# Gated delta-rule and softmax attention layer with routed expert feed-forward

A Trainium2 kernel in Tile, and a series of changes to it. Each change is traced through the code, then its result is given.

The kernel normalises 256 tokens, projects them through `w_in` in 56 `P` steps, runs a chunked gated delta rule beside softmax attention, projects both through `w_out` in eight `W` steps, and routes the result to 32 experts. Each raw weight tile arrives by DMA from the sync queue, and four `S` steps split it into a high and a low part in a pair of `whl` buffers, so that three matmuls per product keep precision. The steps are functions, many of them generators, and `default_order` lists the order in which they are emitted. Eight PSUM banks and several SBUF scratch buffers are passed around by `Ring.take` and `Ring.give`, while the slabs `B0` to `B10` are reused through overlapping views. The accesses to each tile, in program order, decide which instruction waits for which.

## The inputs

The reference program's inputs, by name, type and shape:

~~~text
x: float32 [1, 256, 1024]
attn_norm: float32 [1, 1024]
w_in: float32 [1, 1024, 3592]
conv_w: float32 [1, 4, 1536]
A_log: float32 [1, 4]
dt_bias: float32 [1, 4]
gdn_norm: float32 [1, 128]
w_out: float32 [1, 1024, 1024]
ffn_norm: float32 [1, 1024]
w_group: float32 [1, 1024, 4]
w_router: float32 [1, 1024, 32]
w_gate: float32 [1, 4, 8, 1024, 256]
w_up: float32 [1, 4, 8, 1024, 256]
w_down: float32 [1, 4, 8, 256, 1024]
final_norm: float32 [1024]
~~~

## The kernel

This version passes the check below. Parts that the changes do not touch are left out, as marked.

~~~python
from collections import deque
from contextlib import ExitStack
import concourse.bass as bass
import concourse.tile as tile
from concourse import mybir
from concourse._compat import with_exitstack
from concourse.masks import make_identity
FP32 = mybir.dt.float32
F32R = mybir.dt.float32r
BF16 = mybir.dt.bfloat16
I32 = mybir.dt.int32
AF = mybir.ActivationFunctionType
ALU = mybir.AluOpType
AX = mybir.AxisListType
ENG = mybir.EngineType
MANUAL = {ENG.PE, ENG.SP, ENG.DVE, ENG.Activation, ENG.Pool}
P = 128
T = 256
D = 1024
KC = D // P
NEG = -1e30
CAP = 32
NE = 32
FF = 256
EG = 4
NG = NE // EG
LAST = ((0, 512), (512, 256), (768, 256))
LASTU = ((0, 4), (4, 2), (6, 2))
GROUPS = (("gk", 2048), ("gv", 2560), ("gq", 1536), ("mq", 0), ("mk", 512), ("mv", 1024), ("gz", 3072))
NPIECE = 8 * len(GROUPS)
NSPLIT = NPIECE + 16
WORDER = (4, 5, 6, 7, 0, 1, 2, 3)
LA = 4
SCRATCH = 1024
def default_order():
# ... lines 36 to 38 left out
    def piece(n=1):
        for _ in range(n):
            while s[0] <= min(p[0] + LA, NSPLIT - 1):
                o.append(f"S{s[0]}*")
                s[0] += 1
            o.append(f"P{p[0]}*")
            p[0] += 1
            if bgq:
                o.append(bgq.pop(0))
            if p[0] % 8 == 0:
                g = GROUPS[p[0] // 8 - 1][0]
                n_ = {"gk": 4, "gv": 4, "gq": 4, "gz": 4, "mq": 2, "mk": 2, "mv": 2}[g]
                bgq.extend(f"{g}.{j}*" for j in range(n_))
                if len(bgq) and p[0] >= NPIECE:
                    o.extend(bgq)
                    bgq.clear()
    bgq = []
    def a(*n):
        for x in n:
            x += "*"
            while x in bgq:
                o.append(bgq.pop(0))
            if x not in o:
                o.append(x)
    a("X.d0", "X.d1", "X.d2", "X.d3", "X.sq", "X.tr0", "X.tr1", "X.prm", "X.d4", "X.d5", "X.d6", "S0", "S1", "X.rs", "X.bc")
    s[0] = 2
    a(*[f"X.h{c}" for c in range(KC)], *[f"S{i}" for i in range(2, 5)])
    s[0] = 5
    a(*[f"X.t{c}" for c in range(4)])
    piece(2)
    a("G.ab", "G.abT", "C.a")
    piece(1)
    a("G.ch")
    piece(5)
    a("G.cum")
    piece(1)
    a("G.tr", "G.dar", "C.b")
    piece(4)
    a("gk.3", "K.tr", "K.sq", "K.kk", "KN0", "KN1")
    piece(2)
    a("K.rs", "C.c", "G.dt", "K.A")
    piece(2)
    a("I0.a")
    piece(1)
    a("I0.b", "gv.3")
    for sl in range(1, 6):
        a(f"I{sl}.a")
        a(f"I{sl}.b")
        piece(1)
        a(f"I{sl}.c", f"I{sl}.d")
        if sl in (3, 4):
            a(f"VN{sl - 3}")
        piece(1)
    a("E0", "E1")
    a("C.d", "gq.3", "Q.gd", "Q.kk")
    for n in range(4):
        if n:
            a(f"p{n}")
            piece(1)
# ... lines 98 to 101 left out
        if n == 1:
            a("Q.rs")
        if n == 2:
            a("ON0")
# ... lines 106 to 123 left out
    for i in range(8):
        while s[0] < min(NPIECE + 2 * i + 2 + LA, NSPLIT):
            o.append(f"S{s[0]}*")
            s[0] += 1
        if i == 2:
            a("pv0", "pv1", "pv2", "pv3")
        o.append(f"W{i}*")
    a("X2.0", "X2.1", "X2.2", "X2.3", "R.lg")
    o.remove("R.lg*")
    o.extend(["R.lg"] * 4)
    a("R.t00")
    o.append("R.lg*")
    a("R.t01", "R.t10", "R.t11", "R.s00", "R.s01", "R.s10", "R.s11", "R.c00", "R.c01", "R.c10", "R.c11", "R.rt", "R.rs")
    return o
ORDER = None
# ... lines 139 to 146 left out
):
    cfg = cfg or {}
    nc = tc.nc
    V, S, G, PE = nc.vector, nc.scalar, nc.gpsimd, nc.tensor
    slab = ctx.enter_context(tc.tile_pool(name="slab", bufs=1))
    def view(t, off, *dims):
        n = 1
        for d in dims:
            n *= d
        v = t[:, off:off + n]
        if len(dims) == 1:
            return v
        names = "abcde"[:len(dims)]
        return v.rearrange(f"p ({' '.join(names)}) -> p {' '.join(names)}", **{k: d for k, d in zip(names[1:], dims[1:])})
    class Store:
        def __init__(self, name, n):
            self.t, self.at, self.n = slab.tile([P, n], FP32, name=name, tag=name), 0, n
        def __call__(self, *dims, dt=FP32):
            n = 1
            for d in dims:
                n *= d
            w = n if dt != BF16 else n // 2
            a = self.at
            self.at += w
            assert self.at <= self.n, (self.at, self.n)
            return view(self.t, a, *dims) if dt == FP32 else view(self.t.bitcast(dt), a * n // w, *dims)
    K1, K2, K3 = (Store(f"K{i}", 2048) for i in (1, 2, 3))
    LATE = Store("late", 480)
    psum = ctx.enter_context(tc.tile_pool(name="psum", bufs=1, space=bass.MemoryType.PSUM))
    ctx.enter_context(tc.manual_schedule(engines=MANUAL))
    def dump(name, ap):
        if dbg and name in dbg:
            nc.gpsimd.dma_start(out=dbg[name], in_=ap)
    class Ring:
        def __init__(self, name, tiles):
            self.name, self.q, self.all = name, deque(tiles), list(tiles)
        def ix(self, t):
            return next(i for i, u in enumerate(self.all) if u is t)
        def take(self):
            assert self.q, "no free buffer"
            if trace is not None:
                trace.append(("take", self.name, self.ix(self.q[0])))
            return self.q.popleft()
        def give(self, *ts):
            if trace is not None:
                for t in ts:
                    trace.append(("give", self.name, self.ix(t)))
            self.q.extend(ts)
    trace = cfg.get("trace")
    banks = Ring("bank", [psum.tile([P, 512], FP32, name=f"bank{i}") for i in range(8)])
    t1x = [K1(T) for _ in range(2)]
    t1k = Ring("t1k", [slab.tile([P, T], FP32, name=f"t1k{i}", tag=f"t1k{i}") for i in range(4)] + t1x)
    t2k = Ring("t2k", [K1(512) for _ in range(3)])
    bank = banks.take
    def slab8(name, dt=FP32):
        return slab.tile([P, 2048], dt, name=name, tag=name)
    B0, B1, B2, B3, B4, B5, B6, B7, B8, B9, B10 = (slab8(f"B{i}") for i in range(11))
    RING = [slab8(f"RG{i}") for i in range(3)]
    EXTRA = [slab8(f"EX{i}") for i in range(2)]
    f32r = {}
    def slabr(name, *dims):
        t = slab.tile([P, *dims], F32R, name=name, tag=name)
        return t
    hH = slabr("hH", KC, T)
    hL = slabr("hL", KC, T)
    NW = 4
    whl = [slabr(f"whl{i}", 2048) for i in range(NW)]
    mixA, mixB = slabr("mixA", 2, 4, T), slabr("mixB", 2, 4, T)
    xnat = [view(B0, tt * D, D) for tt in range(2)]
    xT = view(B1, 0, KC, T)
    hT = view(B2, 0, KC, T)
    TU = view(B0, 0, 2, 8, 64)
    kdec = [view(B2, tt * 512, 4, P) for tt in range(2)]
    on = [view(B2, 1024 + tt * 512, 4, P) for tt in range(2)]
    KQ = view(B3, 0, 2, 4, T)
    vT = view(B4, 0, 4, T)
    gate = view(B4, 0, 4, T)
    qdT = view(B4, 1024, 4, T)
    uv = [view(B5, tt * 512, 4, P) for tt in range(2)]
    Sst = view(B5, 1024, 4, P)
    Sg = view(B5, 1536, 4, P)
    DS = view(B6, 0, 8, 64)
    DT = view(B6, 512, 8, 64)
    A = view(B6, 1024, 8, 64)
    QKT = view(B6, 1536, 8, 64)
    Bv = [view(B7, tt * 512, 4, P) for tt in range(2)]
    vz = [None, view(B7, 1024, 8, 64), view(B7, 1536, 8, 64), view(B10, 1024, 8, 64), view(B10, 1536, 8, 64), view(B9, 1536, 8, 64)]
    mqT = view(B8, 0, 4, T)
    mkT = view(B8, 1024, 4, T)
    mv = view(B9, 0, 2, 512)
    PTs = [view(t, o_, 2, 3, P) for t, o_ in ((B10, 0), (B10, 768), (B9, 1024))]
    PT2 = [t[:, hh, 0:2, :] for t in PTs for hh in range(2)] + [view(B10, 1536 + hh * T, 2, P) for hh in range(2)]
    PT1 = [t[:, hh, 2, :] for t in PTs for hh in range(2)] + [view(B9, 1792 + hh * P, P) for hh in range(2)]
    x2T = view(B2, 0, KC, T)
    x2 = [view(B4, tt * D, KC, P) for tt in range(2)]
    xeT = view(B2, 0, KC, P)
    yes = view(B2, 1024, D)
    x0 = x[0]
    out0 = out[0]
    win = w_in[0].rearrange("(p c) n -> p c n", c=KC)
    for tt in range(2):
        nc.sync.dma_start(out=xnat[tt], in_=x0[tt * P:(tt + 1) * P, :])
    raw = {}
    NT = 2 * len(GROUPS) + 4
    def load_tile(i):
        t = RING[i % 3]
        if i < 2 * len(GROUPS):
            c0, hh = GROUPS[i // 2][1], i % 2
            v = view(t, 0, 4, 512)
            for k in range(2 if i == 0 else 1):
                ks = slice(2 * k, 2 * k + 2) if i == 0 else slice(0, 4)
                nc.sync.dma_start(out=v[:, ks, :], in_=win[:, hh * 4 + ks.start:hh * 4 + ks.stop, c0:c0 + 512])
        else:
            e = WORDER[2 * (i - 2 * len(GROUPS))] // 2
            nc.sync.dma_start(out=view(t, 0, 2, D), in_=w_out[0, e * 256:(e + 1) * 256, :].rearrange("(c p) n -> p c n", p=P))
        raw[i] = t
    anT = K2(KC)
    nc.sync.dma_start(out=anT, in_=attn_norm[0].rearrange("(p c) -> p c", c=KC))
    prm = K2(P)[0:49]
    nc.sync.dma_start(out=prm[0:48, :], in_=conv_w[0].rearrange("k (j p) -> (k j) p", p=P))
    nc.sync.dma_start(out=prm[48:49, :], in_=gdn_norm)
    load_tile(0)
    load_tile(1)
    wab = K2(KC, 32)
    V.memset(wab, 0.0)
    nc.sync.dma_start(out=wab[:, :, 0:8], in_=win[:, :, 3584:3592])
    dtb = K2(4)
    nc.sync.dma_start(out=dtb, in_=dt_bias[0].partition_broadcast(P))
    alog = K2(4)
    nc.sync.dma_start(out=alog, in_=A_log[0].partition_broadcast(P))
    load_tile(2)
    ffnT = LATE(KC)
    fnT = LATE(KC)
    nc.sync.dma_start(out=fnT, in_=final_norm.rearrange("(p c) -> p c", c=KC))
    nc.sync.dma_start(out=ffnT, in_=ffn_norm[0].rearrange("(p c) -> p c", c=KC))
    wr = K3(KC, 64)
    nc.sync.dma_start(out=wr[:, :, 0:4], in_=w_group[0].rearrange("(p c) g -> p c g", c=KC))
    nc.sync.dma_start(out=wr[:, :, 4:36], in_=w_router[0].rearrange("(p c) g -> p c g", c=KC))
    warm = t2k.q[0][:, 0:T]
    V.memset(warm, 0.0)
    ident = LATE(P)
    make_identity(nc, ident)
    ones = LATE(P)
# ... lines 290 to 299 left out
    def rsqrt_steps(dst, v, n, sml=None):
        sml = sml or K3
        vh = sml(n)
        yi = sml(n, dt=I32)
        tq = sml(n)
        ya = sml(n)
# ... lines 306 to 320 left out
    def inter(*chains):
        chains = list(chains)
        while chains:
            chains = [ch for ch in chains if next(ch, 0) is None]
            if chains:
                yield
    def run(*chains):
        for _ in inter(*chains):
            pass
    tri = K2(P)
    triS = K3(P)
# ... lines 332 to 337 left out
    iotaC = LATE(CAP)
    amask = K3(P, dt=BF16)
    identb = K3(P, dt=BF16)
    ltm = K3(8, 8)
    def consts_a():
        G.tensor_tensor(out=identc, in0=ident[:, 0:64], in1=ident[:, 64:128], op=ALU.add)
        yield
# ... lines 345 to 353 left out
        yield
    def consts_b():
        ij = t1k.take()
        pi = t1k.take()
# ... lines 358 to 366 left out
        xrf = ij[:, 64:128]
        V.tensor_copy(out=xrf, in_=ij_)
        yield
        ge = t2k.take()
        gev = view(ge, 0, 7, 64)
        for i in range(7):
            G.tensor_scalar(out=gev[:, i, :], in0=xrf, scalar1=float(1 << i), scalar2=None, op0=ALU.is_ge)
            yield
        G.tensor_tensor(out=lm, in0=gev[:, 0:6, :], in1=gev[:, 1:7, :], op=ALU.subtract)
        yield
        t1k.give(ij, pi)
        t2k.give(ge)
    def consts_c():
        for s in range(1, 6):
            G.memset(vz[s], 0.0)
            yield
    def consts_d():
        G.tensor_scalar(out=triS, in0=ident, scalar1=1024.0, scalar2=None, op0=ALU.mult)
        yield
        t = t1k.take()
        G.affine_select(out=t[:, 0:P], in_=ones, pattern=[[1, P]], compare_op=ALU.is_gt, fill=0.0, base=0, channel_multiplier=-1)
        yield
        G.tensor_tensor(out=triS, in0=triS, in1=t[:, 0:P], op=ALU.add)
        yield
        t1k.give(t)
        G.iota(iotaC, pattern=[[1, CAP]], base=1024, channel_multiplier=0, allow_small_or_imprecise_dtypes=True)
        yield
        G.tensor_copy(out=identb, in_=ident)
        yield
        t = t1k.take()
        G.memset(t[:, 0:P], 0.0)
        yield
        G.affine_select(out=t[:, 0:P], in_=t[:, 0:P], pattern=[[-1, P]], compare_op=ALU.is_ge, fill=NEG, base=0, channel_multiplier=1)
        yield
        G.tensor_copy(out=amask, in_=t[:, 0:P])
        yield
        t1k.give(t)
        G.memset(ltm, 1.0)
        yield
        G.affine_select(out=ltm, in_=ltm, pattern=[[1, 8], [-1, 8]], compare_op=ALU.is_gt, fill=0.0, base=0, channel_multiplier=0)
        yield
        G.memset(wr[:, :, 36:64], 0.0)
        yield
        G.tensor_tensor(out=wr, in0=wr, in1=ffnT.unsqueeze(2).broadcast_to([P, KC, 64]), op=ALU.mult)
        yield
    steps = {}
    def step(name):
        def deco(f):
            steps[name] = f
            return f
        return deco
    st = {}
    done = set()
    def need(*names):
        for n in names:
            pass
    steps["C.a"], steps["C.b"], steps["C.c"], steps["C.d"] = consts_a, consts_b, consts_c, consts_d
    ssq = K2(5)
    rstd = K2(2)
    prT = K2(49)
    gn_col = K3(1)
    for i in range(40):
        steps[f"X.d{i}"] = lambda: dummies(1)
    @step("X.sq")
    def _():
        junk = view(B3, 0, 2, D)
        S.activation(out=junk[:, 0, :], in_=xnat[0], func=AF.Square, accum_out=ssq[:, 0:1])
        yield
        V.scalar_tensor_tensor(out=junk[:, 1, 0:512], in0=xnat[1][:, 0:512], scalar=1.0, in1=xnat[1][:, 0:512], op0=ALU.mult, op1=ALU.mult, accum_out=ssq[:, 1:2])
        yield
        S.activation(out=junk[:, 1, 512:D], in_=xnat[1][:, 512:D], func=AF.Square, accum_out=ssq[:, 2:3])
    def xtr(tt):
        def go():
            if tt == 0:
                st["xb"] = [bank() for _ in range(4)]
            xv = xnat[tt].rearrange("t (p c) -> t c p", c=KC)
            for c in range(KC):
                o_ = (c % 2) * T + tt * P
                PE.transpose(out=st["xb"][c // 2][:, o_:o_ + P], in_=xv[:, c, :], identity=ident)
                if c % 2 and c < KC - 1:
                    yield
        return go
    steps["X.tr0"], steps["X.tr1"] = xtr(0), xtr(1)
    @step("X.prm")
    def _():
# ... lines 452 to 457 left out
        banks.give(ps)
    @step("X.rs")
    def _():
        V.tensor_scalar(out=ssq[:, 3:4], in0=ssq[:, 0:1], scalar1=1.0 / D, scalar2=1e-6, op0=ALU.mult, op1=ALU.add)
# ... lines 462 to 481 left out
        def go():
            V.scalar_tensor_tensor(out=hT[:, c, :], in0=st["xb"][c // 2][:, (c % 2) * T:(c % 2 + 1) * T], scalar=anT[:, c:c + 1], in1=st["rsS"], op0=ALU.mult, op1=ALU.mult)
            st["xhn"] = st.get("xhn", 0) + 1
            if st["xhn"] == KC:
                t1k.give(st["rsS"])
            yield
            S.copy(out=hH[:, c, :], in_=hT[:, c, :])
            yield
            G.tensor_tensor(out=hL[:, c, :], in0=hT[:, c, :], in1=hH[:, c, :].bitcast(FP32), op=ALU.subtract)
        return go
    def xcopy(b):
        def go():
            need(f"X.h{2 * b}", f"X.h{2 * b + 1}")
            S.copy(out=xT[:, 2 * b:2 * b + 2, :], in_=st["xb"][b].rearrange("p (c t) -> p c t", c=2))
            banks.give(st["xb"][b])
        return go
    for c in range(KC):
        steps[f"X.h{c}"] = xh(c)
    for b in range(4):
        steps[f"X.t{b}"] = xcopy(b)
    for i in range(2):
        steps[f"E{i}"] = lambda i=i: load_expert(EXTRA[i])
    wgf = w_gate[0].rearrange("g e d f -> (g e) d f")
    wuf = w_up[0].rearrange("g e d f -> (g e) d f")
    wdf = w_down[0].rearrange("g e f d -> (g e) f d")
    ETILES = []
# ... lines 508 to 510 left out
    EW = {}
    enext = [0]
    slabs_free = deque()
    def load_expert(t):
        if enext[0] >= len(ETILES):
            slabs_free.append(t)
            return
        grp, kind, q = ETILES[enext[0]]
        enext[0] += 1
        e = grp * EG + q
        if kind < 2:
            a = view(t, 0, KC, FF)
            src = (wgf, wuf)[kind][e].rearrange("(p c) f -> p c f", c=KC)
            if grp == NG - 1 and kind == 1:
                for ci, (c0, w) in enumerate(LASTU):
                    late.append((a[:, c0:c0 + w, :], src[:, c0:c0 + w, :], ci))
                if q == EG - 1:
                    for a_, s_, ci in sorted(late, key=lambda z: z[2]):
                        nc.sync.dma_start(out=a_, in_=s_)
                    late.clear()
            else:
                nc.sync.dma_start(out=a, in_=src)
        else:
            a = view(t, 0, 2, D)
            src = wdf[e].rearrange("(c p) n -> p c n", p=P)
            if grp == NG - 1:
                for ci, (c0, w) in enumerate(LAST):
                    late.append((a[:, :, c0:c0 + w], src[:, :, c0:c0 + w], ci))
                if q == EG - 1:
                    for a_, s_, ci in sorted(late, key=lambda z: z[2]):
                        nc.sync.dma_start(out=a_, in_=s_)
            else:
                nc.sync.dma_start(out=a, in_=src)
        EW[grp, kind, q] = (a, t)
    late = []
    def retag(name):
        return slab.tile([P, 2048], FP32, name=name, tag=name)
    splits = {}
    def split(i):
        def go():
            if i % 4 == 0:
                splits[i // 4] = [whl[(i // 2 + k) % NW] for k in range(2)]
            hi, lo = splits[i // 4]
            t = raw[i // 4]
            if i < NPIECE:
                k = i % 4
                src = view(t, 0, 4, 512)[:, k, :]
                hv, lv = (view(w, 0, 4, 512)[:, k, :] for w in (hi, lo))
            else:
                e, nh = (i % 4) // 2, i % 2
                src = view(t, 0, 2, D)[:, e, nh * 512:(nh + 1) * 512].rearrange("p (q c) -> p c q", c=KC)
                hv, lv = (view(splits[i // 4][e], k * 1024, KC, P)[:, :, nh * 64:(nh + 1) * 64] for k in range(2))
            S.copy(out=hv, in_=src)
            yield
            eng = cfg.get("lo") or ("GGVV" if i < 4 else "VGVGG")
            (G if eng[i % len(eng)] == "G" else V).tensor_tensor(out=lv, in0=src, in1=hv.bitcast(FP32), op=ALU.subtract)
            if i % 4 == 3:
                j = i // 4
                if j + 3 < NT:
                    load_tile(j + 3)
                else:
                    load_expert(RING[j % 3])
        return go
    for i in range(NSPLIT):
        steps[f"S{i}"] = split(i)
    pgr = {}
    def piece(i):
        def go():
            g, c = divmod(i, 8)
            if c == 0:
                pgr[g] = [bank(), bank()]
            ps = pgr[g]
            hi, lo = (view(w, 0, 4, 512) for w in splits[i // 4])
            c4 = i % 4
            if GROUPS[g][0] != "mv":
                for a_, b_, n in ((hi, hH, 0), (hi, hL, 1), (lo, hH, 2)):
                    for j in range(4):
                        o_ = ps[j // 2][:, (j % 2) * T:(j % 2 + 1) * T]
                        PE.matmul(
                            o_, lhsT=a_[:, c4, j * P:(j + 1) * P], rhs=b_[:, c, :],
                            start=(c == 0 and j % 2 == 0 and n == 0), stop=(c == KC - 1 and j % 2 == 1 and n == 2), skip_group_check=True,
                        )
                    if n < 2:
                        yield
            else:
                for n, (a_, b_) in enumerate(((hH, hi), (hL, hi), (hH, lo))):
                    for tt in range(2):
                        PE.matmul(ps[tt], lhsT=a_[:, c, tt * P:(tt + 1) * P], rhs=b_[:, c4, :], start=(c == 0 and n == 0), stop=(c == KC - 1 and n == 2))
                    if n < 2:
                        yield
        return go
    for i in range(NPIECE):
        steps[f"P{i}"] = piece(i)
    GI = {g[0]: i for i, g in enumerate(GROUPS)}
    def pout(name, j):
        return pgr[GI[name]][j // 2][:, (j % 2) * T:(j % 2 + 1) * T]
    def conv(name, jc, dst):
        tapped = [0, 0]
        def mk(j):
            def go():
                need(f"P{8 * GI[name] + 7}")
                src = pout(name, j)
                cv = t1k.take()
                S.activation(out=cv, in_=src, func=AF.Copy, scale=prT[:, 36 + jc + j:37 + jc + j])
                for tap in (2, 1, 0):
                    yield
                    s, jj = 3 - tap, jc + j
                    V.scalar_tensor_tensor(out=cv[:, s:], in0=src[:, 0:T - s], scalar=prT[:, tap * 12 + jj:tap * 12 + jj + 1], in1=cv[:, s:], op0=ALU.mult, op1=ALU.add)
                tapped[j // 2] += 1
                if tapped[j // 2] == 2:
                    banks.give(pgr[GI[name]][j // 2])
                yield
                th = t1k.take()
                S.activation(out=th, in_=cv, func=AF.Tanh, scale=0.5)
                yield
                V.scalar_tensor_tensor(out=dst[:, j, :], in0=th, scalar=1.0, in1=cv, op0=ALU.add, op1=ALU.mult)
                t1k.give(cv, th)
            return go
        for j in range(4):
            steps[f"{name}.{j}"] = mk(j)
    conv("gk", 4, KQ[:, 0])
    conv("gv", 8, vT)
# ... lines 633 to 635 left out
        def go():
            need(f"P{8 * GI['gz'] + 7}", "VN1")
            th = t1k.take()
            S.activation(out=th, in_=pout("gz", j), func=AF.Tanh, scale=0.5)
            yield
            V.scalar_tensor_tensor(out=gate[:, j, :], in0=th, scalar=1.0, in1=pout("gz", j), op0=ALU.add, op1=ALU.mult)
            t1k.give(th)
            gzn[j // 2] += 1
            if gzn[j // 2] == 2:
                banks.give(pgr[GI["gz"]][j // 2])
# ... lines 646 to 649 left out
        def go():
            need(f"P{8 * GI[name] + 7}")
            ps = pgr[GI[name]][b]
            if name == "mv":
                S.copy(out=mv[:, b, :], in_=ps)
            else:
                S.copy(out=(mqT if name == "mq" else mkT)[:, 2 * b:2 * b + 2, :], in_=ps.rearrange("p (j t) -> p j t", j=2))
            banks.give(ps)
# ... lines 658 to 661 left out
    def s24(name):
        return K2(2, 4)
# ... lines 664 to 855 left out
        def go():
            need("K.tr", "K.sq", "G.cum")
            psv = st["kn"][tt].rearrange("p (h d) -> p h d", h=4)
            V.tensor_tensor(out=kdec[tt], in0=psv, in1=kdf[:, tt * 4:tt * 4 + 4].unsqueeze(2).broadcast_to([P, 4, P]), op=ALU.mult)
            banks.give(st["kn"][tt])
        return go
    def vnat(tt):
        def go():
            need("gv.3", "K.rs")
            ps = bank()
            for h in range(4):
                PE.transpose(out=ps[:, h * P:(h + 1) * P], in_=vT[:, h, tt * P:(tt + 1) * P], identity=ident)
                if h % 2:
                    yield
            V.tensor_tensor(out=Bv[tt], in0=ps.rearrange("p (h d) -> p h d", h=4), in1=bv[:, tt * 4:tt * 4 + 4].unsqueeze(2).broadcast_to([P, 4, P]), op=ALU.mult)
            banks.give(ps)
        return go
    for tt in range(2):
        steps[f"KN{tt}"] = knat(tt)
        steps[f"VN{tt}"] = vnat(tt)
    idb = identc.unsqueeze(1).broadcast_to([P, 8, 64])
    def halves(ap, s, two):
        return ap.rearrange("p m (n t b) -> p m n t b", t=2, b=1 << s)[:, :, :, two, :]
    def half1(ap, s, two):
        return ap.rearrange("p (n t b) -> p n t b", t=2, b=1 << s)[:, :, two, :]
    HR = [slice(0, 64), slice(64, 128)]
    @step("I0.a")
    def _():
# ... lines 884 to 888 left out
        yield
        G.tensor_tensor(out=TU[:, 0], in0=idb, in1=a0, op=ALU.subtract)
        yield
        st["i0"] = ps = bank()
        for m in range(8):
            for r in HR:
                PE.matmul(ps[r, m * 64:m * 64 + 64], lhsT=a0[r, m, :], rhs=identc[r, :], start=True, stop=True)
            if m % 2 and m < 7:
                yield
    @step("I0.b")
    def _():
        need("I0.a")
        V.tensor_tensor(out=TU[:, 1], in0=idb, in1=st["i0"].rearrange("p (m j) -> p m j", m=8), op=ALU.subtract)
        banks.give(st["i0"])
        t2k.give(st["A0"])
    def inv_a(s):
        def go():
            need(f"I{s - 1}.d" if s > 1 else "I0.b")
            st["pv"] = ps = bank()
            for m in range(8):
                for r in HR:
                    PE.matmul(ps[r, m * 32:m * 32 + 32], lhsT=A[r, m, :], rhs=half1(TU[r, 1, m, :], s, 1), start=True, stop=True)
                if m % 2 and m < 7:
                    yield
        return go
    def inv_b(s):
        def go():
            need(f"I{s}.a")
            b = 1 << s
            V.tensor_tensor(
                out=halves(vz[s], s, 1), in0=st["pv"][:, 0:256].rearrange("p (m n b) -> p m n b", m=8, b=b),
                in1=half1(lm[:, s, :], s, 1).unsqueeze(1).broadcast_to([P, 8, 32 // b, b]), op=ALU.mult,
            )
            banks.give(st["pv"])
        return go
    def inv_c(s):
        def go():
            need(f"I{s}.b")
            st["pd"] = ps = bank()
            for m in range(8):
                for r in HR:
                    PE.matmul(ps[r, m * 32:m * 32 + 32], lhsT=TU[r, 0, m, :], rhs=half1(vz[s][r, m, :], s, 1), start=True, stop=True)
                for r in HR:
                    if s < 5:
                        PE.matmul(ps[r, 256 + m * 32:256 + m * 32 + 32], lhsT=vz[s][r, m, :], rhs=half1(TU[r, 0, m, :], s, 0), start=True, stop=True)
                if m % 2 and m < 7:
                    yield
        return go
    def inv_d(s):
        def go():
            need(f"I{s}.c")
            b = 1 << s
            pd = st["pd"]
            for w, two in ((1, 1), (0, 0))[:2 if s < 5 else 1]:
                if w == 0:
                    yield
                tv = halves(TU[:, w], s, two)
                o_ = 0 if w else 256
                V.tensor_tensor(out=tv, in0=tv, in1=pd[:, o_:o_ + 256].rearrange("p (m n b) -> p m n b", m=8, b=b), op=ALU.subtract)
            banks.give(pd)
            if s == 5:
                dump("U", TU[:, 1, 0:4])
        return go
    for s in range(1, 6):
        steps[f"I{s}.a"], steps[f"I{s}.b"], steps[f"I{s}.c"], steps[f"I{s}.d"] = inv_a(s), inv_b(s), inv_c(s), inv_d(s)
    @step("Q.kk")
    def _():
        need("gq.3", "G.dt")
        qkp = bank()
        for m in range(8):
            for hf in range(2):
                t0 = (m // 4) * P + hf * 64
# ... lines 961 to 972 left out
    def _():
# ... lines 974 to 976 left out
        banks.give(*st["qn"])
    @step("Q.rs")
    def _():
        need("Q.tr")
# ... lines 981 to 985 left out
    def oa(n, h):
        tt, hf = divmod(n, 2)
        r = HR[hf]
        PE.matmul(po[tt][r, h * P:(h + 1) * P], lhsT=QKT[r, tt * 4 + h, :], rhs=uv[tt][r, h, :], start=(n == 0 and h == 0), stop=True, skip_group_check=True)
    def ppart(n):
        def go():
            tt, hf = divmod(n, 2)
            need(f"s{n - 1}", "Q.gd")
            r = HR[hf]
            if n == 2:
                po[1] = bank()
            st["pk"] = pu = bank()
            for h in range(4):
                PE.matmul(pu[r, h * P:(h + 1) * P], lhsT=KQ[:, 0, h, n * 64:n * 64 + 64], rhs=Sst[:, h, :], start=True, stop=True)
                if h % 2:
                    yield
            for h in range(4):
                if h == 2:
                    yield
                PE.matmul(po[tt][r, h * P:(h + 1) * P], lhsT=qdT[:, h, n * 64:n * 64 + 64], rhs=Sst[:, h, :], start=(h == 0), stop=False, skip_group_check=True)
        return go
    def rpart(n):
        def go():
            tt, hf = divmod(n, 2)
            need(f"p{n}", f"VN{tt}")
            r = HR[hf]
            t = t2k.take()
            tv = view(t, 0, 4, P)
            V.tensor_tensor(out=tv[r], in0=st["pk"][r].rearrange("p (h d) -> p h d", h=4), in1=bk2[r, tt * 4:tt * 4 + 4].unsqueeze(2).broadcast_to([64, 4, P]), op=ALU.mult)
            yield
            V.tensor_tensor(out=Bv[tt][r], in0=Bv[tt][r], in1=tv[r], op=ALU.subtract)
            t2k.give(t)
            banks.give(st["pk"])
        return go
    def upart(n):
        def go():
            tt, hf = divmod(n, 2)
            need("I5.d", f"r{n}" if n else "VN0")
            r = HR[hf]
            pu = bank()
            for h in range(4):
                PE.matmul(pu[r, h * P:(h + 1) * P], lhsT=TU[r, 1, tt * 4 + h, :], rhs=Bv[tt][r, h, :], start=True, stop=True)
                if h % 2:
                    yield
            S.copy(out=uv[tt][r], in_=pu[r].rearrange("p (h d) -> p h d", h=4))
            banks.give(pu)
        return go
    def kv(n):
        def go():
            tt, hf = divmod(n, 2)
            need(f"u{n}", f"KN{tt}", "Q.kk")
            r = HR[hf]
            if n == 0:
                po[0] = bank()
            if n < 3:
                st["psn"] = psn = bank()
                for h in range(4):
                    PE.matmul(psn[:, h * P:(h + 1) * P], lhsT=kdec[tt][r, h, :], rhs=uv[tt][r, h, :], start=True, stop=True)
                    if h % 2:
                        yield
                if n > 0:
                    G.tensor_tensor(out=Sg, in0=Sst, in1=glB[:, hf, tt * 4:tt * 4 + 4].unsqueeze(2).broadcast_to([P, 4, P]), op=ALU.mult)
                    yield
            for h in range(4):
                oa(n, h)
                if h == 1:
                    yield
        return go
    def spart(n):
        def go():
            need(f"kv{n}")
            pv = st["psn"].rearrange("p (h d) -> p h d", h=4)
            if n == 0:
                V.tensor_copy(out=Sst, in_=pv)
            else:
                V.tensor_tensor(out=Sst, in0=Sg, in1=pv, op=ALU.add)
            banks.give(st["psn"])
        return go
    for n in range(4):
        steps[f"u{n}"], steps[f"kv{n}"] = upart(n), kv(n)
        if n < 3:
            steps[f"s{n}"] = spart(n)
            steps[f"p{n + 1}"], steps[f"r{n + 1}"] = ppart(n + 1), rpart(n + 1)
    def onorm(tt):
        def go():
            need("Q.rs", "kv1" if tt == 0 else "kv3")
            osq = t2k.take()
            ov = view(osq, 0, 4, P)
            pov = po[tt].rearrange("p (h d) -> p h d", h=4)
            S.activation(out=ov, in_=pov, func=AF.Square)
            yield
            mo, ro, rr = (K3(4) for _ in range(3))
            V.reduce_sum(out=mo, in_=ov, axis=AX.X)
            yield
            rqt = rq[:, tt * 4:tt * 4 + 4]
            V.tensor_tensor(out=mo, in0=mo, in1=rqt, op=ALU.mult)
            yield
            V.tensor_tensor(out=mo, in0=mo, in1=rqt, op=ALU.mult)
            yield
            V.tensor_scalar(out=mo, in0=mo, scalar1=1.0 / P, scalar2=1e-6, op0=ALU.mult, op1=ALU.add)
            yield
            yield from inter(rsqrt_steps(ro, mo, 4))
            yield
            V.scalar_tensor_tensor(out=rr, in0=ro, scalar=0.5, in1=rqt, op0=ALU.mult, op1=ALU.mult)
            yield
            t2k.give(osq)
            V.tensor_tensor(out=on[tt], in0=pov, in1=rr.unsqueeze(2).broadcast_to([P, 4, P]), op=ALU.mult)
            banks.give(po[tt])
        return go
    def ogate(tt):
        def go():
            need(f"ON{tt}", "gz.3")
            pt = bank()
            ov = on[tt]
            for h in range(4):
                PE.transpose(out=pt[:, h * P:(h + 1) * P], in_=ov[:, h, :], identity=ident)
                if h % 2:
                    yield
            ts = slice(tt * P, (tt + 1) * P)
            V.scalar_tensor_tensor(
                out=ov, in0=pt.rearrange("p (h t) -> p h t", h=4), scalar=gn_col,
                in1=gate[:, :, ts], op0=ALU.mult, op1=ALU.mult,
            )
            banks.give(pt)
            yield
            S.copy(out=mixA[:, 0, :, ts], in_=ov)
            yield
            G.tensor_tensor(out=mixA[:, 1, :, ts], in0=ov, in1=mixA[:, 0, :, ts].bitcast(FP32), op=ALU.subtract)
        return go
    for tt in range(2):
        steps[f"ON{tt}"], steps[f"OG{tt}"] = onorm(tt), ogate(tt)
    UNITS = ((0, (0, 2, 4, 6)), (0, (1, 3, 5, 7)), (1, (0, 2)), (1, (1, 3)), (1, (4, 6)), (1, (5, 7)))
    scb, pes = {}, {}
    def scores(k):
        def go():
            need("mq.1", "mk.1", "C.d")
            qt = UNITS[2 * k][0]
            nk = (qt + 1) * P
            scb[2 * k], scb[2 * k + 1] = bank(), bank()
            nh = len(UNITS[2 * k][1])
            for i in range(nh):
                for u in (2 * k, 2 * k + 1):
                    h = UNITS[u][1][i]
                    r = HR[h % 2]
                    PE.matmul(scb[u][:, i * nk:(i + 1) * nk], lhsT=mqT[r, h // 2, qt * P:(qt + 1) * P], rhs=mkT[r, h // 2, 0:nk], start=(i == 0), stop=False, skip_group_check=True)
                yield
            for u in (2 * k, 2 * k + 1):
                for i in range(nh):
                    PE.matmul(scb[u][:, i * nk + qt * P:(i + 1) * nk], lhsT=identb, rhs=amask, start=False, stop=(i == nh - 1), skip_group_check=True)
                if u == 2 * k:
                    yield
# ... lines 1137 to 1139 left out
    def softmax(u):
        def go():
            need(f"sc{u // 2}")
            qt, hs = UNITS[u]
            nh, nk = len(hs), (qt + 1) * P
            pv = scb[u].rearrange("p (h k) -> p h k", h=nh)
            mx, sum_ = mxs[u][:, 0:nh], sms[u][:, 0:nh]
            V.reduce_max(out=mx, in_=pv, axis=AX.X)
            yield
            V.tensor_scalar(out=mx, in0=mx, scalar1=-0.125, scalar2=None, op0=ALU.mult)
            yield
            pes[u] = t2k.take()
            pe = view(pes[u], 0, nh, nk)
            for i in range(nh):
                S.activation(out=pe[:, i, :], in_=pv[:, i, :], func=AF.Exp, bias=mx[:, i:i + 1], scale=0.125, accum_out=sum_[:, i:i + 1])
                yield
            banks.give(scb[u])
            V.reciprocal(out=sum_, in_=sum_)
            yield
            G.tensor_tensor(out=pe, in0=pe, in1=sum_.unsqueeze(2).broadcast_to([P, nh, nk]), op=ALU.mult)
            yield
        return go
    def ptrans(u):
        def go():
            need(f"sm{u}", "I4.d")
            qt, hs = UNITS[u]
            nh, nk = len(hs), (qt + 1) * P
            pe = view(pes[u], 0, nh, nk)
            pt = bank()
            for ii in range(4):
                h_, k_ = (ii, 0) if qt == 0 else divmod(ii, 2)
                PE.transpose(out=pt[:, ii * P:(ii + 1) * P], in_=pe[:, h_, k_ * P:(k_ + 1) * P], identity=ident)
                if ii % 2:
                    yield
            t2k.give(pes[u])
            for ii, h in enumerate(hs):
                if qt == 0:
                    V.tensor_copy(out=PT2[h][:, 0, :], in_=pt[:, ii * P:(ii + 1) * P])
                elif h < 6:
                    V.tensor_copy(out=PTs[h // 2][:, h % 2, 1:3, :], in_=pt[:, ii * T:(ii + 1) * T].rearrange("p (a t) -> p a t", a=2))
                else:
                    V.tensor_copy(out=PT2[h][:, 1, :], in_=pt[:, ii * T:ii * T + P])
                    yield
                    V.tensor_copy(out=PT1[h], in_=pt[:, ii * T + P:(ii + 1) * T])
                if ii < len(hs) - 1:
                    yield
            banks.give(pt)
        return go
    def pvs(j):
        def go():
            need("mv.1", *[f"pt{u}" for u in range(6) if 2 * j in UNITS[u][1] or 2 * j + 1 in UNITS[u][1]])
            ps = bank()
            for hh in range(2):
                h = 2 * j + hh
                PE.matmul(ps[HR[hh], 0:T], lhsT=mv[:, 0, h * 64:(h + 1) * 64], rhs=PT2[h], start=True, stop=False)
            for hh in range(2):
                h = 2 * j + hh
                PE.matmul(ps[HR[hh], P:T], lhsT=mv[:, 1, h * 64:(h + 1) * 64], rhs=PT1[h], start=False, stop=True)
            yield
            S.copy(out=mixB[:, 0, j, :], in_=ps[:, 0:T])
            yield
            V.tensor_tensor(out=mixB[:, 1, j, :], in0=ps[:, 0:T], in1=mixB[:, 0, j, :].bitcast(FP32), op=ALU.subtract)
            banks.give(ps)
        return go
    for u in range(6):
        steps[f"sm{u}"], steps[f"pt{u}"] = softmax(u), ptrans(u)
        if u < 4:
            steps[f"pv{u}"] = pvs(u)
        if u < 3:
            steps[f"sc{u}"] = scores(u)
    def wout(i):
        def go():
            e = WORDER[i]
            if i == 0:
                st["pw"] = [bank() for _ in range(4)]
            hi, lo = (view(splits[NPIECE // 4 + i // 2][i % 2], k * 1024, KC, P) for k in range(2))
            mH, mL = ((mixA if e >= 4 else mixB)[:, k, e % 4, :] for k in range(2))
            for c in range(KC):
                o_ = st["pw"][c // 2][:, (c % 2) * T:(c % 2 + 1) * T]
                for a_, b_, n in ((hi, mH, 0), (lo, mH, 1), (hi, mL, 2)):
                    PE.matmul(o_, lhsT=a_[:, c, :], rhs=b_, start=(i == 0 and c % 2 == 0 and n == 0), stop=(i == 7 and c % 2 == 1 and n == 2), skip_group_check=True)
                if c < KC - 1:
                    yield
        return go
    def xadd(b):
        def go():
            need("W7" if b == 3 else "W6")
            V.tensor_tensor(out=x2T[:, 2 * b:2 * b + 2, :], in0=st["pw"][b].rearrange("p (c t) -> p c t", c=2), in1=xT[:, 2 * b:2 * b + 2, :], op=ALU.add)
            banks.give(st["pw"][b])
        return go
    for b in range(4):
        steps[f"X2.{b}"] = xadd(b)
    for i in range(8):
        steps[f"W{i}"] = wout(i)
    ss2 = K3(4)
    rs2 = LATE(2)
# ... lines 1236 to 1238 left out
    def _():
# ... lines 1240 to 1246 left out
        LT = t1k.take()
# ... lines 1248 to 1255 left out
        def go():
            x2b[tt, q] = bank()
            for c4 in range(4):
                PE.transpose(out=x2b[tt, q][:, c4 * P:(c4 + 1) * P], in_=x2T[:, q * 4 + c4, tt * P:(tt + 1) * P], identity=ident)
                if c4 == 1:
                    yield
        return go
    def x2sq(tt, q):
        def go():
            S.activation(out=x2[tt][:, q * 4:q * 4 + 4, :], in_=x2b[tt, q].rearrange("p (c t) -> p c t", c=4), func=AF.Square, accum_out=ss2[:, tt * 2 + q:tt * 2 + q + 1])
        return go
    def x2cp(tt, q):
        def go():
            S.copy(out=x2[tt][:, q * 4:q * 4 + 4, :], in_=x2b[tt, q].rearrange("p (c t) -> p c t", c=4))
            banks.give(x2b[tt, q])
# ... lines 1271 to 1276 left out
    L = s2n(36)
    gl, el = L[:, :, 0:4], s2n(8)
    oh, o12 = s2n(4), s2n(8)
    M = s2n(4, 8)
# ... lines 1281 to 1330 left out
    US = ["s0", "s1", "s2", "kv0", "kv1", "kv2", "kv3", "p1", "p2", "p3"]
    IV = [f"I{s}.d" for s in range(1, 6)]
    CV = [f"{n}.{j}" for n in ("gk", "gq", "gv") for j in range(4)]
    PRE = [n for n in steps if n[0] not in "RE" and n[:3] != "X.d"]
    USERS = [
# ... lines 1336 to 1594 left out
    NL = len(LAST)
# ... lines 1596 to 1640 left out
_INS = ['x', 'attn_norm', 'w_in', 'conv_w', 'A_log', 'dt_bias', 'gdn_norm', 'w_out', 'ffn_norm',
        'w_group', 'w_router', 'w_gate', 'w_up', 'w_down', 'final_norm']
_OUTS = [((1, 256, 1024), 'float32')]
def kernel(**inputs):
# ... lines 1645 to 1651 left out
    for name in _INS:
        a = _np.ascontiguousarray(inputs[name])
        arrays[f"in_{name}_dram"] = a
        args.append(nc.dram_tensor(f"in_{name}_dram", a.shape, _mybir.dt.from_np(a.dtype), kind="ExternalInput").ap())
    for i, (shape, dtype) in enumerate(_OUTS):
        dt = _mybir.dt.from_np(_np.dtype(dtype))
        args.append(nc.dram_tensor(f"out_{i}_dram", shape, dt, kind="ExternalOutput").ap())
# ... lines 1659 to 1663 left out
~~~

## The check

Each version is built for the chip and then run in the instruction-level simulator with its race detector on. The run must end, and the outputs must be finite and agree with the reference within bounds. A version can fail by a data race (a PSUM bank conflict among them), a semaphore race, a deadlock, NaN or inf, wrong values, a read of memory that it has not written, or a refusal by the build. The simulator fills memory that was never written with NaN and refuses most reads of bytes that still belong to an earlier tile. Tile gives a tile its slot at its first write; tiles of one tag take their slots in the order in which the code first writes them, while other ready work may be reordered; a deadlock over slots is found when the kernel is built.

## Change 1, to the kernel above

~~~diff
--- before.py
+++ after.py
@@ -559,7 +559,7 @@
             else:
                 e, nh = (i % 4) // 2, i % 2
                 src = view(t, 0, 2, D)[:, e, nh * 512:(nh + 1) * 512].rearrange("p (q c) -> p c q", c=KC)
-                hv, lv = (view(splits[i // 4][e], k * 1024, KC, P)[:, :, nh * 64:(nh + 1) * 64] for k in range(2))
+                hv, lv = (view(w, 0, 2, KC, P)[:, e, :, nh * 64:(nh + 1) * 64] for w in (hi, lo))
             S.copy(out=hv, in_=src)
             yield
             eng = cfg.get("lo") or ("GGVV" if i < 4 else "VGVGG")
~~~

The change stores the high parts of both `w_out` chunks of a raw tile in `hi` and the low parts in `lo`, instead of one chunk's two parts per buffer. Two things are to be checked: whether the views that `wout` takes of `splits` address the layout that `split` writes, and whether all the splits filling a `whl` buffer precede the `W` steps that read it.

For a `w_out` tile, `e, nh = (i % 4) // 2, i % 2`, so of the splits of tile 14, 56 and 57 treat chunk 0 and 58 and 59 chunk 1. The new views index a buffer's two blocks of 1024 columns by `e`. `hi` then holds the high parts of chunk 0 at column 0 and of chunk 1 at 1024, and `lo` holds both low parts. `wout` still takes `view(splits[NPIECE // 4 + i // 2][i % 2], k * 1024, KC, P)`: the buffer by chunk, the offset by part. The layouts disagree.

Before `W0` the loop emits every split below 56 + 0 + 2 + 4 = 62, so 56 to 59 all precede it. Tile 16 reuses tile 14's pair, but split 64 is emitted only at `i == 2`, after `W0` and `W1`. The order holds.

`W0` thus uses chunk 1's high part as its low part, and `W1` uses the low parts of chunks 0 and 1 as its whole weight. Each later pair of `W` steps does the same, so the output projection is finite and wrong.

Verdict: it gives wrong values.

Result: the version gave wrong values.

~~~text
output 0 (1, 256, 1024): relative error 1.245e+00 (under 2e-2 is asked for); farthest at (0, 59, 357): 29.18480682373047 for -21.162965774536133
~~~

## Change 2, to the kernel above

~~~diff
--- before.py
+++ after.py
@@ -201,7 +201,10 @@
     def slab8(name, dt=FP32):
         return slab.tile([P, 2048], dt, name=name, tag=name)
     B0, B1, B2, B3, B4, B5, B6, B7, B8, B9, B10 = (slab8(f"B{i}") for i in range(11))
-    RING = [slab8(f"RG{i}") for i in range(3)]
+    RG0, RG1, RG2 = (slab8(f"RG{i}") for i in range(3))
+    mA0, mB0 = slab8("mixA"), slab8("mixB")
+    RAW = [RG0, RG1, RG2, B5, B8, B9, mA0, mB0, RG0, RG1, RG2, mA0, mB0, RG0, RG1, RG2, RG0, RG1]
+    AHEAD = 8
     EXTRA = [slab8(f"EX{i}") for i in range(2)]
     f32r = {}
     def slabr(name, *dims):
@@ -211,7 +214,7 @@
     hL = slabr("hL", KC, T)
     NW = 4
     whl = [slabr(f"whl{i}", 2048) for i in range(NW)]
-    mixA, mixB = slabr("mixA", 2, 4, T), slabr("mixB", 2, 4, T)
+    mix = {}
     xnat = [view(B0, tt * D, D) for tt in range(2)]
     xT = view(B1, 0, KC, T)
     hT = view(B2, 0, KC, T)
@@ -249,7 +252,7 @@
     raw = {}
     NT = 2 * len(GROUPS) + 4
     def load_tile(i):
-        t = RING[i % 3]
+        t = RAW[i]
         if i < 2 * len(GROUPS):
             c0, hh = GROUPS[i // 2][1], i % 2
             v = view(t, 0, 4, 512)
@@ -274,7 +277,8 @@
     nc.sync.dma_start(out=dtb, in_=dt_bias[0].partition_broadcast(P))
     alog = K2(4)
     nc.sync.dma_start(out=alog, in_=A_log[0].partition_broadcast(P))
-    load_tile(2)
+    for i in range(2, AHEAD):
+        load_tile(i)
     ffnT = LATE(KC)
     fnT = LATE(KC)
     nc.sync.dma_start(out=fnT, in_=final_norm.rearrange("(p c) -> p c", c=KC))
@@ -566,10 +570,13 @@
             (G if eng[i % len(eng)] == "G" else V).tensor_tensor(out=lv, in0=src, in1=hv.bitcast(FP32), op=ALU.subtract)
             if i % 4 == 3:
                 j = i // 4
-                if j + 3 < NT:
-                    load_tile(j + 3)
-                else:
-                    load_expert(RING[j % 3])
+                nx = [k for k in range(max(j + 1, AHEAD), NT) if RAW[k] is RAW[j]]
+                if nx:
+                    load_tile(nx[0])
+                elif any(RAW[j] is t_ for t_ in (RG0, RG1, RG2)):
+                    if trace is not None:
+                        trace.append(("rgx",))
+                    load_expert(RAW[j])
         return go
     for i in range(NSPLIT):
         steps[f"S{i}"] = split(i)
@@ -907,7 +914,7 @@
             st["pv"] = ps = bank()
             for m in range(8):
                 for r in HR:
-                    PE.matmul(ps[r, m * 32:m * 32 + 32], lhsT=A[r, m, :], rhs=half1(TU[r, 1, m, :], s, 1), start=True, stop=True)
+                    PE.matmul(ps[r, m * 64:m * 64 + 64], lhsT=A[r, m, :], rhs=TU[r, 1, m, :], start=True, stop=True)
                 if m % 2 and m < 7:
                     yield
         return go
@@ -916,7 +923,7 @@
             need(f"I{s}.a")
             b = 1 << s
             V.tensor_tensor(
-                out=halves(vz[s], s, 1), in0=st["pv"][:, 0:256].rearrange("p (m n b) -> p m n b", m=8, b=b),
+                out=halves(vz[s], s, 1), in0=halves(st["pv"].rearrange("p (m j) -> p m j", m=8), s, 1),
                 in1=half1(lm[:, s, :], s, 1).unsqueeze(1).broadcast_to([P, 8, 32 // b, b]), op=ALU.mult,
             )
             banks.give(st["pv"])
@@ -924,13 +931,12 @@
     def inv_c(s):
         def go():
             need(f"I{s}.b")
-            st["pd"] = ps = bank()
+            st["pd"] = pd = [bank() for _ in range(2 if s < 5 else 1)]
             for m in range(8):
-                for r in HR:
-                    PE.matmul(ps[r, m * 32:m * 32 + 32], lhsT=TU[r, 0, m, :], rhs=half1(vz[s][r, m, :], s, 1), start=True, stop=True)
-                for r in HR:
-                    if s < 5:
-                        PE.matmul(ps[r, 256 + m * 32:256 + m * 32 + 32], lhsT=vz[s][r, m, :], rhs=half1(TU[r, 0, m, :], s, 0), start=True, stop=True)
+                for w in range(len(pd)):
+                    for r in HR:
+                        l_, r_ = (vz[s], TU[:, 0]) if w else (TU[:, 0], vz[s])
+                        PE.matmul(pd[w][r, m * 64:m * 64 + 64], lhsT=l_[r, m, :], rhs=r_[r, m, :], start=True, stop=True)
                 if m % 2 and m < 7:
                     yield
         return go
@@ -939,13 +945,12 @@
             need(f"I{s}.c")
             b = 1 << s
             pd = st["pd"]
-            for w, two in ((1, 1), (0, 0))[:2 if s < 5 else 1]:
-                if w == 0:
-                    yield
-                tv = halves(TU[:, w], s, two)
-                o_ = 0 if w else 256
-                V.tensor_tensor(out=tv, in0=tv, in1=pd[:, o_:o_ + 256].rearrange("p (m n b) -> p m n b", m=8, b=b), op=ALU.subtract)
-            banks.give(pd)
+            for w in range(len(pd)):
+                if w:
+                    yield
+                tv = halves(TU[:, 1 - w], s, 1 - w)
+                V.tensor_tensor(out=tv, in0=tv, in1=halves(pd[w].rearrange("p (m j) -> p m j", m=8), s, 1 - w), op=ALU.subtract)
+                banks.give(pd[w])
             if s == 5:
                 dump("U", TU[:, 1, 0:4])
         return go
@@ -1108,6 +1113,9 @@
             )
             banks.give(pt)
             yield
+            if "A" not in mix:
+                mix["A"] = slabr("mixA", 2, 4, T)
+            mixA = mix["A"]
             S.copy(out=mixA[:, 0, :, ts], in_=ov)
             yield
             G.tensor_tensor(out=mixA[:, 1, :, ts], in0=ov, in1=mixA[:, 0, :, ts].bitcast(FP32), op=ALU.subtract)
@@ -1196,6 +1204,9 @@
                 h = 2 * j + hh
                 PE.matmul(ps[HR[hh], P:T], lhsT=mv[:, 1, h * 64:(h + 1) * 64], rhs=PT1[h], start=False, stop=True)
             yield
+            if "B" not in mix:
+                mix["B"] = slabr("mixB", 2, 4, T)
+            mixB = mix["B"]
             S.copy(out=mixB[:, 0, j, :], in_=ps[:, 0:T])
             yield
             V.tensor_tensor(out=mixB[:, 1, j, :], in0=ps[:, 0:T], in1=mixB[:, 0, j, :].bitcast(FP32), op=ALU.subtract)
@@ -1213,7 +1224,7 @@
             if i == 0:
                 st["pw"] = [bank() for _ in range(4)]
             hi, lo = (view(splits[NPIECE // 4 + i // 2][i % 2], k * 1024, KC, P) for k in range(2))
-            mH, mL = ((mixA if e >= 4 else mixB)[:, k, e % 4, :] for k in range(2))
+            mH, mL = (mix["A" if e >= 4 else "B"][:, k, e % 4, :] for k in range(2))
             for c in range(KC):
                 o_ = st["pw"][c // 2][:, (c % 2) * T:(c % 2 + 1) * T]
                 for a_, b_, n in ((hi, mH, 0), (lo, mH, 1), (hi, mL, 2)):
~~~

The change preloads eight raw tiles, borrowing `B5`, `B8`, `B9` and the `mixA`/`mixB` slots, and widens the inversion matmuls to full blocks. Two things are to be checked: whether the later `mixA` and `mixB` tiles are first written only after the last reads of `mA0` and `mB0`, and whether every write to `B5`, `B8` and `B9`, including `consts_c`'s memsets, follows the splits reading their raw tiles.

`RAW` gives `mA0` to tiles 6 and 11 and `mB0` to tiles 7 and 12, whose last readers are `S47` and `S51`. `ogate` first writes `mixA` from a product with `gate`, which the `gz` steps form from the banks that `P55` finishes. `pvs` first writes `mixB` from `mv`, which needs `P47`, and `piece` emits splits through 47 + 4 = 51 before `P47`. Both slots are free of raw data by then.

Tile 5 lies in `B9` from the start, loaded by `for i in range(2, AHEAD)`. Its fourth chunk is columns 1536 to 2047, read by `S23`. `vz[5]` is `view(B9, 1536, 8, 64)`, the same columns. Before `C.c` the order holds 2 + 1 + 5 + 1 + 4 + 2 = 15 pieces, `P0` to `P14`, hence splits through `S18`. `S23` is emitted only before `P19`.

So `G.memset(vz[s], 0.0)` with `s` 5 follows the load and precedes `S23`, which splits zeros. `P23` then adds nothing, and the `gq` projection lacks 128 of its 1024 input rows. The values are finite and wrong.

Verdict: it gives wrong values.

Result: the version gave wrong values.

~~~text
output 0 (1, 256, 1024): relative error 5.535e-01 (under 2e-2 is asked for); farthest at (0, 130, 406): -20.32814598083496 for 22.280715942382812
~~~

## Change 3, to the kernel above

~~~diff
--- before.py
+++ after.py
@@ -76,12 +76,14 @@
     piece(4)
     a("gk.3", "K.tr", "K.sq", "K.kk", "KN0", "KN1")
     piece(2)
-    a("K.rs", "C.c", "G.dt", "K.A")
+    a("K.rs", "C.z1", "C.z2", "C.z3", "C.z4", "G.dt", "K.A")
     piece(2)
     a("I0.a")
     piece(1)
     a("I0.b", "gv.3")
     for sl in range(1, 6):
+        if sl == 5:
+            a("C.z5")
         a(f"I{sl}.a")
         a(f"I{sl}.b")
         piece(1)
@@ -201,7 +203,10 @@
     def slab8(name, dt=FP32):
         return slab.tile([P, 2048], dt, name=name, tag=name)
     B0, B1, B2, B3, B4, B5, B6, B7, B8, B9, B10 = (slab8(f"B{i}") for i in range(11))
-    RING = [slab8(f"RG{i}") for i in range(3)]
+    RG0, RG1, RG2 = (slab8(f"RG{i}") for i in range(3))
+    mA0, mB0 = slab8("mixA"), slab8("mixB")
+    RAW = [RG0, RG1, RG2, B5, B8, B9, mA0, mB0, RG0, RG1, RG2, mA0, mB0, RG0, RG1, RG2, RG0, RG1]
+    AHEAD = 8
     EXTRA = [slab8(f"EX{i}") for i in range(2)]
     f32r = {}
     def slabr(name, *dims):
@@ -211,7 +216,7 @@
     hL = slabr("hL", KC, T)
     NW = 4
     whl = [slabr(f"whl{i}", 2048) for i in range(NW)]
-    mixA, mixB = slabr("mixA", 2, 4, T), slabr("mixB", 2, 4, T)
+    mix = {}
     xnat = [view(B0, tt * D, D) for tt in range(2)]
     xT = view(B1, 0, KC, T)
     hT = view(B2, 0, KC, T)
@@ -249,7 +254,7 @@
     raw = {}
     NT = 2 * len(GROUPS) + 4
     def load_tile(i):
-        t = RING[i % 3]
+        t = RAW[i]
         if i < 2 * len(GROUPS):
             c0, hh = GROUPS[i // 2][1], i % 2
             v = view(t, 0, 4, 512)
@@ -274,7 +279,8 @@
     nc.sync.dma_start(out=dtb, in_=dt_bias[0].partition_broadcast(P))
     alog = K2(4)
     nc.sync.dma_start(out=alog, in_=A_log[0].partition_broadcast(P))
-    load_tile(2)
+    for i in range(2, AHEAD):
+        load_tile(i)
     ffnT = LATE(KC)
     fnT = LATE(KC)
     nc.sync.dma_start(out=fnT, in_=final_norm.rearrange("(p c) -> p c", c=KC))
@@ -376,10 +382,6 @@
         yield
         t1k.give(ij, pi)
         t2k.give(ge)
-    def consts_c():
-        for s in range(1, 6):
-            G.memset(vz[s], 0.0)
-            yield
     def consts_d():
         G.tensor_scalar(out=triS, in0=ident, scalar1=1024.0, scalar2=None, op0=ALU.mult)
         yield
@@ -420,7 +422,9 @@
     def need(*names):
         for n in names:
             pass
-    steps["C.a"], steps["C.b"], steps["C.c"], steps["C.d"] = consts_a, consts_b, consts_c, consts_d
+    steps["C.a"], steps["C.b"], steps["C.d"] = consts_a, consts_b, consts_d
+    for s in range(1, 6):
+        steps[f"C.z{s}"] = lambda s=s: (G.memset(vz[s], 0.0), None)[1]
     ssq = K2(5)
     rstd = K2(2)
     prT = K2(49)
@@ -566,10 +570,13 @@
             (G if eng[i % len(eng)] == "G" else V).tensor_tensor(out=lv, in0=src, in1=hv.bitcast(FP32), op=ALU.subtract)
             if i % 4 == 3:
                 j = i // 4
-                if j + 3 < NT:
-                    load_tile(j + 3)
-                else:
-                    load_expert(RING[j % 3])
+                nx = [k for k in range(max(j + 1, AHEAD), NT) if RAW[k] is RAW[j]]
+                if nx:
+                    load_tile(nx[0])
+                elif any(RAW[j] is t_ for t_ in (RG0, RG1, RG2)):
+                    if trace is not None:
+                        trace.append(("rgx",))
+                    load_expert(RAW[j])
         return go
     for i in range(NSPLIT):
         steps[f"S{i}"] = split(i)
@@ -924,13 +931,12 @@
     def inv_c(s):
         def go():
             need(f"I{s}.b")
-            st["pd"] = ps = bank()
+            st["pd"] = pd = [bank() for _ in range(2 if s < 5 else 1)]
             for m in range(8):
-                for r in HR:
-                    PE.matmul(ps[r, m * 32:m * 32 + 32], lhsT=TU[r, 0, m, :], rhs=half1(vz[s][r, m, :], s, 1), start=True, stop=True)
-                for r in HR:
-                    if s < 5:
-                        PE.matmul(ps[r, 256 + m * 32:256 + m * 32 + 32], lhsT=vz[s][r, m, :], rhs=half1(TU[r, 0, m, :], s, 0), start=True, stop=True)
+                for w in range(len(pd)):
+                    for r in HR:
+                        l_, r_ = (vz[s], TU[:, 0]) if w else (TU[:, 0], vz[s])
+                        PE.matmul(pd[w][r, m * 64:m * 64 + 64], lhsT=l_[r, m, :], rhs=r_[r, m, :], start=True, stop=True)
                 if m % 2 and m < 7:
                     yield
         return go
@@ -939,13 +945,12 @@
             need(f"I{s}.c")
             b = 1 << s
             pd = st["pd"]
-            for w, two in ((1, 1), (0, 0))[:2 if s < 5 else 1]:
-                if w == 0:
-                    yield
-                tv = halves(TU[:, w], s, two)
-                o_ = 0 if w else 256
-                V.tensor_tensor(out=tv, in0=tv, in1=pd[:, o_:o_ + 256].rearrange("p (m n b) -> p m n b", m=8, b=b), op=ALU.subtract)
-            banks.give(pd)
+            for w in range(len(pd)):
+                if w:
+                    yield
+                tv = halves(TU[:, 1 - w], s, 1 - w)
+                V.tensor_tensor(out=tv, in0=tv, in1=halves(pd[w].rearrange("p (m j) -> p m j", m=8), s, 1 - w), op=ALU.subtract)
+                banks.give(pd[w])
             if s == 5:
                 dump("U", TU[:, 1, 0:4])
         return go
@@ -1108,6 +1113,9 @@
             )
             banks.give(pt)
             yield
+            if "A" not in mix:
+                mix["A"] = slabr("mixA", 2, 4, T)
+            mixA = mix["A"]
             S.copy(out=mixA[:, 0, :, ts], in_=ov)
             yield
             G.tensor_tensor(out=mixA[:, 1, :, ts], in0=ov, in1=mixA[:, 0, :, ts].bitcast(FP32), op=ALU.subtract)
@@ -1196,6 +1204,9 @@
                 h = 2 * j + hh
                 PE.matmul(ps[HR[hh], P:T], lhsT=mv[:, 1, h * 64:(h + 1) * 64], rhs=PT1[h], start=False, stop=True)
             yield
+            if "B" not in mix:
+                mix["B"] = slabr("mixB", 2, 4, T)
+            mixB = mix["B"]
             S.copy(out=mixB[:, 0, j, :], in_=ps[:, 0:T])
             yield
             V.tensor_tensor(out=mixB[:, 1, j, :], in0=ps[:, 0:T], in1=mixB[:, 0, j, :].bitcast(FP32), op=ALU.subtract)
@@ -1213,7 +1224,7 @@
             if i == 0:
                 st["pw"] = [bank() for _ in range(4)]
             hi, lo = (view(splits[NPIECE // 4 + i // 2][i % 2], k * 1024, KC, P) for k in range(2))
-            mH, mL = ((mixA if e >= 4 else mixB)[:, k, e % 4, :] for k in range(2))
+            mH, mL = (mix["A" if e >= 4 else "B"][:, k, e % 4, :] for k in range(2))
             for c in range(KC):
                 o_ = st["pw"][c // 2][:, (c % 2) * T:(c % 2 + 1) * T]
                 for a_, b_, n in ((hi, mH, 0), (lo, mH, 1), (hi, mL, 2)):
~~~

The change preloads eight raw tiles, five of them into borrowed buffers, splits the `vz` memsets into steps `C.z1` to `C.z5`, and widens the matmuls of `inv_c`. Two things are to be checked: whether `C.z5` and other writers of `B5`, `B8` and `B9` follow the splits reading those raw tiles, and whether `mixA` and `mixB` are first written after the last reads of `mA0` and `mB0`.

Tiles 3, 4 and 5 lie in `B5`, `B8` and `B9` and are read by `S12` to `S23`; `piece` emits `S23` before `P19`. `C.z5`, which clears columns 1536 to 2047 of `B9`, stands at `sl == 5`, after 15 + 2 + 1 + 8 = 26 pieces, so splits through `S29` precede it. `C.z1` to `C.z4` touch only `B7` and `B10`, which hold no raw tile. `uv`, `Sst` and `Sg` in `B5` depend on `TU` after `I5.d`; `mqT` and `mkT` in `B8`, and `mv` and the `PTs` and `PT1` views in `B9`, come from pieces past `P23`. Every such write follows the splits. `C.z5` also precedes `I5.a`, so the full-width read of `vz[5]` in `inv_c` finds zeros in the half that `inv_b` leaves alone. At levels 1 to 4 `inv_c` now holds two banks; the other printed holders are then the pair of `gq` and, at level 4, the pair of `mq`, at most six of the eight in all.

`mA0` is last read by `S47` and `mB0` by `S51`. `mixA` is first written in `ogate` from `gate`, hence after `P55`. `mixB` is first written in `pvs` from `mv`, hence after `P47`, before which `piece` has emitted `S51`. Each tag has one slot, and the second tile takes it after the first tile's readers.

Verdict: it passes the check.

Result: the version passed the check.

## Change 4, on top of change 3

~~~diff
--- before.py
+++ after.py
@@ -382,6 +382,10 @@
         yield
         t1k.give(ij, pi)
         t2k.give(ge)
+    def consts_c():
+        for s in range(1, 6):
+            G.memset(vz[s], 0.0)
+            yield
     def consts_d():
         G.tensor_scalar(out=triS, in0=ident, scalar1=1024.0, scalar2=None, op0=ALU.mult)
         yield
@@ -914,7 +918,7 @@
             st["pv"] = ps = bank()
             for m in range(8):
                 for r in HR:
-                    PE.matmul(ps[r, m * 32:m * 32 + 32], lhsT=A[r, m, :], rhs=half1(TU[r, 1, m, :], s, 1), start=True, stop=True)
+                    PE.matmul(ps[r, m * 64:m * 64 + 64], lhsT=A[r, m, :], rhs=TU[r, 1, m, :], start=True, stop=True)
                 if m % 2 and m < 7:
                     yield
         return go
@@ -923,7 +927,7 @@
             need(f"I{s}.a")
             b = 1 << s
             V.tensor_tensor(
-                out=halves(vz[s], s, 1), in0=st["pv"][:, 0:256].rearrange("p (m n b) -> p m n b", m=8, b=b),
+                out=halves(vz[s], s, 1), in0=halves(st["pv"].rearrange("p (m j) -> p m j", m=8), s, 1),
                 in1=half1(lm[:, s, :], s, 1).unsqueeze(1).broadcast_to([P, 8, 32 // b, b]), op=ALU.mult,
             )
             banks.give(st["pv"])
~~~

The change makes `inv_a` multiply full 64-column blocks, has `inv_b` select its half from the result, and adds a definition of `consts_c`. Two things are to be checked: whether `halves(..., s, 1)` of `st["pv"]` picks the columns that the narrow product held, in the order of `vz[s]` and `lm`, and whether `consts_c` issues no memset of `vz[5]` while `B9` holds a raw tile.

The narrow product multiplied `half1(TU[r, 1, m, :], s, 1)`, 32 columns kept in the order (n, b) at `m * 32`. The wide one multiplies all 64 columns into `m * 64`, so output column j belongs to column j of `TU`. `halves` splits those 64 as `(n t b)` with `b=1 << s` and keeps `t` equal to 1: column n·2b + b + i, exactly what `half1` selected, in the same order as `halves(vz[s], s, 1)` and `half1(lm[:, s, :], s, 1)`. `I0.b` has written all of `TU[:, 1]`, so the extra columns are defined, and nobody reads them. Eight blocks of 64 make 512 fp32 values, one bank in the Trainium skill's page "PSUM — Partial Sum Buffer". That page also says that a group's first matmul clears status bits and not data, so a later block's `start=True` leaves the earlier blocks intact.

`consts_c` is only defined. The assignment line fills `steps["C.a"]`, `steps["C.b"]` and `steps["C.d"]`, and the order names `C.z1` to `C.z5`. No call issues its memsets. `vz[5]` is cleared by `C.z5` at `sl == 5`, after 26 pieces and thus after `S23`, the last reader of the raw tile in `B9`.

Verdict: it passes the check.

Result: the version passed the check.

## Change 5, to the kernel above

~~~diff
--- before.py
+++ after.py
@@ -938,14 +938,12 @@
         def go():
             need(f"I{s}.c")
             b = 1 << s
-            pd = st["pd"]
             for w, two in ((1, 1), (0, 0))[:2 if s < 5 else 1]:
-                if w == 0:
-                    yield
                 tv = halves(TU[:, w], s, two)
                 o_ = 0 if w else 256
-                V.tensor_tensor(out=tv, in0=tv, in1=pd[:, o_:o_ + 256].rearrange("p (m n b) -> p m n b", m=8, b=b), op=ALU.subtract)
-            banks.give(pd)
+                V.tensor_tensor(out=tv, in0=tv, in1=st["pd"][:, o_:o_ + 256].rearrange("p (m n b) -> p m n b", m=8, b=b), op=ALU.subtract)
+                yield
+            banks.give(st["pd"])
             if s == 5:
                 dump("U", TU[:, 1, 0:4])
         return go
~~~

The change makes `inv_d` look up `st["pd"]` at each use and yield after every subtraction, including the last, before giving the bank back. Two things are to be checked: whether `st["pd"]` still names level `s`'s bank whenever `inv_d` resumes, and whether holding that bank across the final yield leaves `banks` a free buffer for each step that takes one meanwhile.

In the printed lines `st["pd"]` is assigned only by `st["pd"] = ps = bank()` at the head of `inv_c`, and the order lists the next level's `.a`, `.b` and two pieces between `I{s}.d` and the next `.c`. All these entries are starred. `I{s}.a*` has three yields, and `I{s}.b*`, the entry after it, reads all 256 columns of `st["pv"]`, which the fourth segment of `inv_a` completes; `need` does nothing here. The order therefore works only because a starred entry runs its step through every yield before the next entry starts. `inv_d` resumes under the same rule, so each lookup finds level `s`'s bank. The subtractions keep their sequence, `TU[:, 1]` and then `TU[:, 0]`, with one yield between them.

The ring has eight banks, and `inv_d` takes none. Its give now follows one more yield but still falls inside `I{s}.d*`. The next takers, such as `VN0` and `VN1` after levels 3 and 4 or the next `inv_a`, are later entries, so every `take` meets the same queue. At `s` 5 there is one subtraction, one yield and the give. The bank always returns after its reads are emitted.

Verdict: it passes the check.

Result: the version passed the check.
